# A change to a kernel

A Trainium2 kernel in Tile. Each change is traced through the code before it is run; then its result is given, and at the end why.

## The inputs

From the reference program:

~~~python
D_MODEL = 1024
BATCH = 1
SEQ = 1024
DEPTH = 1
MEM_LEN = 256
NORM_EPS = 1e-6
GDN_HEADS = 8
GDN_DK = 128
GDN_DV = 128
GDN_CONV = 4
GDN_CHUNK = 64
DIFF_HEADS = 8
DIFF_DH = 64
DIFF_Q_BLOCK = 128
MEM_HEADS = 4
MEM_DH = 256
N_BRANCH = 3
GDN_W = GDN_HEADS * GDN_DV
GDN_QKV_W = 2 * GDN_HEADS * GDN_DK + GDN_W
DIFF_W = DIFF_HEADS * 2 * DIFF_DH
MEM_W = MEM_HEADS * MEM_DH
IN_SPLITS = (GDN_QKV_W, GDN_HEADS, GDN_HEADS, GDN_W, DIFF_W, DIFF_W, DIFF_W, DIFF_W, MEM_W, MEM_W, N_BRANCH * D_MODEL)
IN_COLS = sum(IN_SPLITS)
kernel_name = "hybrid_gdn_diffattn_memxattn_gated_merge"
_drawn_inputs = setup_inputs
def setup_inputs(seed: int = 0) -> dict:
    key = jax.random.key(seed)
    ks = jax.random.split(key, 20)
    f32 = jnp.float32
    nrm = lambda k, shape, scale: jax.random.normal(k, shape, f32) * scale
    x = nrm(ks[0], (BATCH, SEQ, D_MODEL), 1.0)
    mem = nrm(ks[1], (BATCH, MEM_LEN, D_MODEL), 1.0)
    pre_norm_w = 1.0 + nrm(ks[2], (DEPTH, D_MODEL), 0.02)
    post_norm_w = 1.0 + nrm(ks[3], (DEPTH, D_MODEL), 0.02)
    w_in = nrm(ks[4], (DEPTH, D_MODEL, IN_COLS), D_MODEL ** -0.5)
    gdn_conv_w = nrm(ks[5], (DEPTH, GDN_CONV, GDN_QKV_W), GDN_CONV ** -0.5)
    gdn_a_log = jnp.log(jax.random.uniform(ks[6], (DEPTH, GDN_HEADS), f32, 1.0, 16.0))
    dt = jnp.exp(jax.random.uniform(ks[7], (DEPTH, GDN_HEADS), f32, math.log(1e-3), math.log(1e-1)))
    gdn_dt_bias = dt + jnp.log(-jnp.expm1(-dt))
    gdn_norm_w = 1.0 + nrm(ks[8], (DEPTH, GDN_DV), 0.02)
    diff_lambda = nrm(ks[9], (DEPTH, 4, DIFF_DH), 0.1)
    diff_norm_w = 1.0 + nrm(ks[10], (DEPTH, 2 * DIFF_DH), 0.02)
    mem_norm_w = 1.0 + nrm(ks[11], (DEPTH, D_MODEL), 0.02)
    w_mem_kv = nrm(ks[12], (DEPTH, D_MODEL, 2 * MEM_W), D_MODEL ** -0.5)
    w_br_gdn = nrm(ks[13], (DEPTH, GDN_W, D_MODEL), GDN_W ** -0.5)
    w_br_diff = nrm(ks[14], (DEPTH, DIFF_W, D_MODEL), DIFF_W ** -0.5)
    w_br_mem = nrm(ks[15], (DEPTH, MEM_W, D_MODEL), MEM_W ** -0.5)
    w_out = nrm(ks[16], (DEPTH, D_MODEL, D_MODEL), D_MODEL ** -0.5)
    return {"x": x, "mem": mem, "pre_norm_w": pre_norm_w, "post_norm_w": post_norm_w, "w_in": w_in, "gdn_conv_w": gdn_conv_w, "gdn_a_log": gdn_a_log, "gdn_dt_bias": gdn_dt_bias, "gdn_norm_w": gdn_norm_w, "diff_lambda": diff_lambda, "diff_norm_w": diff_norm_w, "mem_norm_w": mem_norm_w, "w_mem_kv": w_mem_kv, "w_br_gdn": w_br_gdn, "w_br_diff": w_br_diff, "w_br_mem": w_br_mem, "w_out": w_out}
def setup_inputs(seed=0):
    import zlib
    import numpy as np
    out = dict(_drawn_inputs(seed))
    spreads = {}
    factors = {'post_norm_w': 4.244,
     'gdn_norm_w': 4.863,
     'diff_lambda': 5.746,
     'diff_norm_w': 5.578,
     'mem_norm_w': 8.0}
    for name, (base, spread) in spreads.items():
        noise = np.random.default_rng([zlib.crc32(name.encode()), seed]).standard_normal(out[name].shape)
        drawn = base * np.exp(spread * noise) if base else spread * noise
        out[name] = __import__('jax').numpy.asarray(drawn.astype(out[name].dtype))
    for name, factor in factors.items():
        out[name] = (out[name] * factor).astype(out[name].dtype)
    return out
~~~

## The kernel

This version passes the check below.

~~~python
import math
from contextlib import ExitStack
import concourse.bass as bass
import concourse.tile as tile
from concourse import mybir
from concourse.masks import make_identity
from concourse._compat import with_exitstack
F32 = mybir.dt.float32
F32R = mybir.dt.float32r
AF = mybir.ActivationFunctionType
ALU = mybir.AluOpType
PSUM = bass.MemoryType.PSUM
DRAM = bass.MemoryType.DRAM
P = 128
S = 1024
D = 1024
KT = D // P
NT = S // P
H = 8
MEM = 256
EPS = 1e-6
NEG = -1.0e30
LAM_INIT = 0.8 - 0.6 * math.exp(-0.3 * 0)
C_QKV = 0
C_AB = 3072
C_Z = 3088
C_DQ = C_Z + 1024
C_DK = C_DQ + 1024
C_DV = C_DK + 1024
C_DZ = C_DV + 1024
C_MQ = C_DZ + 1024
C_MZ = C_MQ + 1024
C_G = C_MZ + 1024
def bc(ap, n):
    return ap.unsqueeze(2).to_broadcast([ap.shape[0], ap.shape[1], n])
def bm(ap, m):
    return ap.unsqueeze(1).to_broadcast([ap.shape[0], m, ap.shape[1]])
@with_exitstack
def hybrid_layer_kernel(
    ctx: ExitStack,
    tc: tile.TileContext,
    x, mem, pre_w, post_w, w_in, conv_w, a_log, dt_bias, gdn_w, lam_v, diff_w,
    mem_w, w_kv, w_bg, w_bd, w_bm, w_out, out,
):
    nc = tc.nc
    x, mem, w_in, conv_w, lam_v, w_kv, w_bg, w_bd, w_bm, w_out, out = (
        t[0] for t in (x, mem, w_in, conv_w, lam_v, w_kv, w_bg, w_bd, w_bm, w_out, out)
    )
    def pool(name, bufs=1, space=None):
        kw = {} if space is None else {"space": space}
        return tc.tile_pool(name=name, bufs=bufs, **kw)
    cp = ctx.enter_context(pool("const"))
    hp = ctx.enter_context(pool("hp"))
    yp = ctx.enter_context(pool("yp"))
    op = ctx.enter_context(pool("op"))
    wp = ctx.enter_context(pool("wp"))
    sm = ctx.enter_context(pool("sm"))
    dp = ctx.enter_context(pool("dp", space=DRAM))
    accp = ctx.enter_context(pool("accp", space=PSUM))
    sidp = ctx.enter_context(pool("sidp", space=PSUM))
    uid = [0]
    def nm(s):
        uid[0] += 1
        return f"{s}_{uid[0]}"
    def ot(shape=(P, 8, P), dt=F32):
        return op.tile(list(shape), dt, name=nm("o"), tag="o", bufs=8)
    def qt(shape=(P, S), dt=F32):
        return op.tile(list(shape), dt, name=nm("q"), tag="q", bufs=8)
    def ht():
        return hp.tile([P, D], F32R, name=nm("h"), tag="h", bufs=16)
    def yt(shape=(P, S), dt=F32):
        return yp.tile(list(shape), dt, name=nm("y"), tag="y", bufs=8)
    def acc():
        return accp.tile([P, S], F32, name=nm("acc"), tag="acc", bufs=2)
    def sd():
        return sidp.tile([P, 4, P], F32, name=nm("sd"), tag="sd", bufs=4)
    def small(shape, tag, bufs=2, dt=F32):
        return sm.tile(list(shape), dt, name=nm(tag), tag=tag, bufs=bufs)
    def cst(shape, name, dt=F32):
        return cp.tile(list(shape), dt, name=name, tag=name)
    V, A, G, T = nc.vector, nc.scalar, nc.gpsimd, nc.tensor
    ident = cst([P, P], "ident")
    make_identity(nc, ident)
    tri = cst([P, P], "tri")
    G.memset(tri, 1.0)
    G.affine_select(tri, tri, pattern=[[1, P]], compare_op=ALU.is_ge, fill=0.0, base=0, channel_multiplier=-1)
    mneg = cst([P, P], "mneg")
    G.memset(mneg, 0.0)
    G.affine_select(mneg, mneg, pattern=[[1, P]], compare_op=ALU.is_ge, fill=NEG, base=0, channel_multiplier=-1)
    ones = cst([P, P], "ones")
    G.memset(ones, 1.0)
    mhalf = cst([P, 8], "mhalf")
    G.memset(mhalf, -0.5)
    phalf = cst([P, 8], "phalf")
    G.memset(phalf, 0.5)
    NR = 96 + 8 + 8 + 1 + 1
    xts = [ot((P, D)) for _ in range(NT)]
    for t in range(3):
        nc.sync.dma_start(xts[t], x[t * P:(t + 1) * P, :])
    rows = yt([NR, P])
    nc.sync.dma_start(rows[0:96, :], conv_w.rearrange("j (t p) -> (j t) p", p=P))
    nc.sync.dma_start(rows[96:104, :], pre_w.rearrange("o (t p) -> (o t) p", p=P))
    nc.sync.dma_start(rows[104:112, :], mem_w.rearrange("o (t p) -> (o t) p", p=P))
    nc.sync.dma_start(rows[112:113, :], gdn_w)
    nc.sync.dma_start(rows[113:114, :], diff_w)
    for t in range(3, NT):
        nc.sync.dma_start(xts[t], x[t * P:(t + 1) * P, :])
    cols = cst([P, NR], "cols")
    pr = sd()
    T.transpose(pr[:, 0, :NR], rows, ident[:NR, :NR])
    V.tensor_copy(cols, pr[:, 0, :NR])
    prew = cols[:, 96:104]
    memw = cols[:, 104:112]
    gdnw = cols[:, 112:113]
    dfw = cst([P, 1], "dfw")
    V.tensor_scalar(dfw, cols[:, 113:114], 1.0 - LAM_INIT, None, op0=ALU.mult)
    def rpow(out_, in_, mul, add, half):
        t = small([P, 8], "rp", 4)
        n = in_.shape[-1]
        V.tensor_scalar(t[:, :n], in_, mul, add, op0=ALU.mult, op1=ALU.add)
        G.tensor_tensor(out_, t[:, :n], half[:, :n], op=ALU.pow)
    def wsplit(src):
        shape = list(src.shape)
        raw = wp.tile(shape, F32, name=nm("wr"), tag="wr", bufs=3)
        nc.sync.dma_start(raw, src)
        hi = wp.tile(shape, F32R, name=nm("wh"), tag="wh", bufs=2)
        A.copy(hi, raw)
        lo = wp.tile(shape, F32R, name=nm("wl"), tag="wl", bufs=2)
        V.tensor_tensor(lo, raw, hi.bitcast(F32), op=ALU.subtract)
        return hi, lo
    def wcols(w, j, col, ncol=P):
        return w[j * 512:(j + 1) * 512, col:col + ncol].rearrange("(k p) c -> p k c", p=P)
    threads = []
    def spawn(gen):
        threads.append(gen)
    def tick():
        for g in list(threads):
            if next(g, threads) is threads:
                threads.remove(g)
    def until(cond):
        while not cond():
            tick()
    def flush():
        until(lambda: not threads)
    def pause(n):
        for _ in range(n):
            yield
    def late(n, gen):
        yield from pause(n)
        yield from gen
    def gemm(w, col, hh, hl):
        ps = acc()
        for j in range(2):
            hi, lo = wsplit(wcols(w, j, col))
            for kk in range(4):
                k = 4 * j + kk
                for f in range(2):
                    sl = slice(f * 512, f * 512 + 512)
                    T.matmul(ps[:, sl], lhsT=hi[:, kk], rhs=hh[k][:, sl], start=(k == 0), stop=False)
                    T.matmul(ps[:, sl], lhsT=hi[:, kk], rhs=hl[k][:, sl], start=False, stop=False)
                for f in range(2):
                    sl = slice(f * 512, f * 512 + 512)
                    T.matmul(ps[:, sl], lhsT=lo[:, kk], rhs=hh[k][:, sl], start=False, stop=(k == 7))
                tick()
        return ps
    hh = [ht() for _ in range(KT)]
    hl = [ht() for _ in range(KT)]
    for g4 in range(2):
        xs = []
        for t4 in range(4):
            t = 4 * g4 + t4
            xt = xts[t]
            ss = small([P, 1], "ss", 4)
            A.activation(qt((P, D)), xt, AF.Square, accum_out=ss)
            rs = small([P, 1], "rs", 4)
            rpow(rs, ss, 1.0 / D, EPS, mhalf)
            V.tensor_scalar(xt, xt, rs, None, op0=ALU.mult)
            xs.append(xt)
        for k in range(KT):
            pt = sd()
            for t4 in range(4):
                T.transpose(pt[:, t4], xs[t4][:, k * P:(k + 1) * P], ident)
            sl = slice(g4 * 512, g4 * 512 + 512)
            pf = pt.rearrange("p a b -> p (a b)")
            A.activation(hh[k][:, sl], pf, AF.Copy, scale=prew[:, k:k + 1])
            V.scalar_tensor_tensor(hl[k][:, sl], pf, prew[:, k:k + 1], hh[k][:, sl].bitcast(F32),
                                   op0=ALU.mult, op1=ALU.subtract)
    os = {}
    def channels(n, o, wcol):
        res = qt()
        for b in range(2):
            pt = sd()
            for c4 in range(4):
                T.transpose(pt[:, c4], o[:, 4 * b + c4], ident)
            A.activation(res[:, b * 512:(b + 1) * 512], pt.rearrange("p a b -> p (a b)"), AF.Copy, scale=wcol)
            if b == 0:
                yield
        os[n] = res
    yscr = dp.tile([KT, P, S], F32, name="yscr")
    yh, yl = [], []
    gts = {}
    def zmul(n, zcol, tile_):
        pz = gemm(w_in, zcol + n * P, hh, hl)
        sz = tile_()
        A.activation(sz, pz, AF.Silu)
        until(lambda: n in os)
        V.tensor_tensor(os[n], os[n], sz, op=ALU.mult)
    def gate(bi, n):
        pg = gemm(w_in, C_G + bi * D + n * P, hh, hl)
        gt = xtile()
        A.activation(gt, pg, AF.Sigmoid)
        gts[n] = gt
    def branch(bi, w_b, ahead, beside=None):
        oh, ol = [], []
        for n in range(KT):
            o = os.pop(n)
            hi = yt(dt=F32R)
            A.copy(hi, o)
            lo = ot((P, S), F32R)
            V.tensor_tensor(lo, o, hi.bitcast(F32), op=ALU.subtract)
            oh.append(hi)
            ol.append(lo)
        for n in range(KT):
            if n == 4 and beside:
                spawn(beside())
            for m in range(n + ahead + 1):
                if m < KT and m >= n and m not in gts:
                    gate(bi, m)
            if bi:
                yp_ = xtile()
                nc.sync.dma_start(yp_, yscr[n])
            pb = gemm(w_b, n * P, oh, ol)
            t = gts.pop(n)
            V.tensor_tensor(t, pb, t, op=ALU.mult)
            if bi:
                G.tensor_tensor(t, t, yp_, op=ALU.add)
            if bi < 2:
                nc.sync.dma_start(yscr[n], t)
            else:
                new = (lambda: qt((P, S), F32R)) if n < 4 else ht
                hi, lo = new(), new()
                A.copy(hi, t)
                V.tensor_tensor(lo, t, hi.bitcast(F32), op=ALU.subtract)
                yh.append(hi)
                yl.append(lo)
    with ExitStack() as gx:
        gp = gx.enter_context(pool("gp"))
        def vtile(shape=(P, S), dt=F32):
            return gp.tile(list(shape), dt, name=nm("v"), tag="v", bufs=4)
        def et(shape=(P, 512), dt=F32):
            return gp.tile(list(shape), dt, name=nm("e"), tag="e", bufs=3)
        wab = et((P, KT, 2, 16), F32R)
        raw = et((P, KT, 16))
        nc.sync.dma_start(raw, w_in[:, C_AB:C_AB + 16].rearrange("(k p) c -> p k c", p=P))
        A.copy(wab[:, :, 0], raw)
        V.tensor_tensor(wab[:, :, 1], raw, wab[:, :, 0].bitcast(F32), op=ALU.subtract)
        pab = acc()
        for k in range(KT):
            for f in range(2):
                sl = slice(f * 512, f * 512 + 512)
                w2 = wab[:, k].rearrange("p a b -> p (a b)")
                T.matmul(pab[:32, sl], lhsT=w2, rhs=hh[k][:, sl], start=(k == 0), stop=False)
                T.matmul(pab[:32, sl], lhsT=w2, rhs=hl[k][:, sl], start=False, stop=(k == 7))
        ab = gp.tile([P, NT, 16], F32, name="ab")
        hdt = cst([P, 2, 8], "hdt")
        nc.sync.dma_start(hdt[:, 0], a_log.to_broadcast([P, 8]))
        nc.sync.dma_start(hdt[:, 1], dt_bias.to_broadcast([P, 8]))
        nea = cst([P, 8], "nea")
        def hc(name):
            return gp.tile([P, 8, NT], F32, name=name)
        beta, negG, negeG, eGl, eLG = (hc(n) for n in ("beta", "negG", "negeG", "eGl", "eLG"))
        gscr = dp.tile([64, P], F32, name="gscr")
        ready = set()
        def decays():
            abT = vtile((32, S))
            A.copy(abT, pab[:32])
            yield
            pt = sd()
            pv = pt.rearrange("p a b -> p (a b)")[:, :256].rearrange("p (c e) -> p c e", e=32)
            for c in range(NT):
                T.transpose(pv[:, c], abT[:, c * P:(c + 1) * P], ident[:32, :32])
            ab0 = et((P, NT, 16))
            A.copy(ab0, pv[:, :, 0:16])
            V.tensor_tensor(ab, pv[:, :, 16:32], ab0, op=ALU.add)
            A.activation(nea, hdt[:, 0], AF.Exp)
            V.tensor_scalar(nea, nea, -1.0, None, op0=ALU.mult)
            yield
            scratch = et((P, 6, 8, NT))
            gg, xa, e, s, u, acc_s = (scratch[:, n] for n in range(6))
            aT = ab[:, :, 0:8].rearrange("p c h -> p h c")
            bT = ab[:, :, 8:16].rearrange("p c h -> p h c")
            A.activation(beta, bT, AF.Exp, scale=-1.0)
            V.tensor_scalar(beta, beta, 1.0, None, op0=ALU.add)
            V.reciprocal(beta, beta)
            V.tensor_tensor(xa, aT, bc(hdt[:, 1], NT), op=ALU.add)
            V.tensor_scalar(e, xa, -1.0, None, op0=ALU.mult)
            V.tensor_tensor(e, e, xa, op=ALU.min)
            A.activation(e, e, AF.Exp)
            V.tensor_scalar(u, e, 2.0, None, op0=ALU.add)
            V.reciprocal(u, u)
            V.tensor_tensor(s, e, u, op=ALU.mult)
            V.tensor_tensor(u, s, s, op=ALU.mult)
            V.tensor_scalar(acc_s, u, 1.0 / 19, 1.0 / 17, op0=ALU.mult, op1=ALU.add)
            for n in (15, 13, 11, 9, 7, 5, 3, 1):
                V.tensor_tensor(acc_s, acc_s, u, op=ALU.mult)
                V.tensor_scalar(acc_s, acc_s, 1.0 / n, None, op0=ALU.add)
            V.tensor_tensor(acc_s, acc_s, s, op=ALU.mult)
            V.tensor_scalar(xa, xa, 0.0, None, op0=ALU.max)
            V.tensor_scalar(acc_s, acc_s, 2.0, None, op0=ALU.mult)
            V.tensor_tensor(xa, xa, acc_s, op=ALU.add)
            V.tensor_tensor(gg, xa, bc(nea, NT), op=ALU.mult)
            gflat = gg.rearrange("p h c -> p (h c)")
            yield from pause(4)
            pg = sd()
            T.matmul(pg[:, 0, :64], lhsT=tri, rhs=gflat, start=True, stop=True)
            T.matmul(pg[:, 1, :64], lhsT=ones, rhs=gflat, start=True, stop=True)
            T.matmul(pg[:64, 2, :], lhsT=gflat, rhs=tri, start=True, stop=True)
            f64 = lambda t: t.rearrange("p h c -> p (h c)")
            V.tensor_scalar(f64(negG), pg[:, 0, :64], -1.0, None, op0=ALU.mult)
            A.activation(f64(negeG), pg[:, 0, :64], AF.Exp)
            A.activation(f64(eGl), pg[:, 1, :64], AF.Exp)
            V.tensor_scalar(negeG, negeG, -1.0, None, op0=ALU.mult)
            V.tensor_tensor(f64(eLG), pg[:, 1, :64], f64(negG), op=ALU.add)
            A.activation(eLG, eLG, AF.Exp)
            gT = et((64, P))
            A.copy(gT, pg[:64, 2, :])
            nc.sync.dma_start(gscr, gT)
            ready.add("decays")
        spawn(decays())
        def conv_head(col, tile_):
            t = (col - C_QKV) // P
            ps = gemm(w_in, col, hh, hl)
            a = tile_((P, S))
            wj = lambda j: cols[:, j * 24 + t:j * 24 + t + 1]
            A.activation(a, ps, AF.Copy, scale=wj(3))
            for s_ in (1, 2, 3):
                V.scalar_tensor_tensor(a[:, s_:], ps[:, :S - s_], wj(3 - s_), a[:, s_:],
                                       op0=ALU.mult, op1=ALU.add)
            A.activation(a, a, AF.Silu)
            return a
        fj, nk = hc("fj"), hc("nk")
        lscr = [dp.tile([4, 4, 8, 32, 32], F32, name=nm("lscr")) for _ in range(2)]
        xscr = [dp.tile([2, 4, 4, 8, 32, 32], F32, name=nm("xscr")) for _ in range(2)]
        def transposed(src, b, ps):
            for c4 in range(4):
                c = 4 * b + c4
                T.transpose(ps[:, c4], src[:, c * P:(c + 1) * P], ident)
        def squares(src, ss):
            for b in range(2):
                ps = sd()
                transposed(src, b, ps)
                sq = et((P, 4, P))
                A.activation(sq, ps, AF.Square)
                V.tensor_reduce(ss[:, 4 * b:4 * b + 4], sq, axis=mybir.AxisListType.X, op=ALU.add)
                yield
        def decay(h, gm):
            nc.sync.dma_start(gm, gscr[8 * h:8 * h + 8, :].rearrange("c i -> (c i)").partition_broadcast(P))
            yield from pause(2)
            V.tensor_tensor(gm, gm, bm(mneg, 8), op=ALU.add)
            yield from pause(1)
            for c in range(8):
                A.activation(gm[:, c], gm[:, c], AF.Exp, bias=negG[:, h, c:c + 1])
        def chunk_products(b, dst, kT, rt, gm, diag=None):
            pl = sd()
            for c4 in range(4):
                cs = slice((4 * b + c4) * P, (4 * b + c4 + 1) * P)
                T.matmul(pl[:, c4], lhsT=kT[:, cs], rhs=rt[:, cs], start=True, stop=True)
            bs = slice(4 * b, 4 * b + 4)
            V.tensor_tensor(dst[:, bs], pl, gm[:, bs], op=ALU.mult)
            if diag is not None:
                tmp = et((P, 4, P))
                V.tensor_tensor(tmp, pl, bm(ident, 4), op=ALU.mult)
                V.tensor_reduce(diag[:, bs], tmp, axis=mybir.AxisListType.X, op=ALU.add)
        kT, LTs, XT, vs, qs = {}, {}, {}, {}, {}
        pre = {}
        def key(h):
            kT[h] = conv_head(C_QKV + 1024 + h * P, yt)
            spawn(key_side(h))
        def key_side(h):
            while "decays" not in ready:
                yield
            yield from pause(3)
            L = LTs[h] = ot()
            yield from decay(h, L)
            ssk = small([P, 8], "ssk")
            for b in range(2):
                chunk_products(b, L, kT[h], kT[h], L, ssk)
                yield
            V.tensor_scalar(fj[:, h], ssk, EPS, None, op0=ALU.add)
            V.reciprocal(fj[:, h], fj[:, h])
            V.tensor_tensor(fj[:, h], fj[:, h], beta[:, h], op=ALU.mult)
            G.tensor_tensor(L, L, bc(fj[:, h], P), op=ALU.mult)
            rpow(nk[:, h], ssk, 1.0, EPS, phalf)
            yield
            for b in range(4):
                sl = slice(32 * b, 32 * b + 32)
                nc.sync.dma_start(lscr[h // 4][b, h % 4].rearrange("c j i -> j c i"), L[sl, :, sl])
            ready.add(("key", h))
        def inverses(g):
            while not all(("key", 4 * g + h4) in ready for h4 in range(4)):
                yield
            nb = qt((P, 32, 32))
            xb = qt((P, 32, 32))
            yield
            nc.sync.dma_start(nb, lscr[g].rearrange("b h c j i -> (b h c) j i"))
            G.memset(xb, 0.0)
            G.memset(xb.rearrange("p i c -> p (i c)")[:, 0:1024:33], 1.0)
            tmp = yt((P, 256))
            yield from pause(2)
            for j in range(31):
                m, n = 31 - j, j + 1
                tv = tmp[:, :m * n].rearrange("p (i c) -> p i c", c=n)
                V.tensor_tensor(tv, bc(nb[:, j, j + 1:32], n), bm(xb[:, j, 0:n], m), op=ALU.mult)
                V.tensor_tensor(xb[:, j + 1:32, 0:n], xb[:, j + 1:32, 0:n], tv, op=ALU.subtract)
                if 5 < j < 26 or j % 2:
                    yield
            V.tensor_copy(nb.rearrange("p c i -> p i c"), xb)
            yield
            nc.sync.dma_start(xscr[g][0].rearrange("b h c j i -> (b h c) j i"), nb)
            nc.sync.dma_start(xscr[g][1].rearrange("b h c j i -> (b h c) j i"), xb)
            yield
            for h4 in (0, 2):
                yield from combine(g, h4)
        def combine(g, h4):
            hs = (4 * g + h4, 4 * g + h4 + 1)
            Xd = yt((P, 2, 8, 64))
            G.memset(Xd, 0.0)
            for n, h in enumerate(hs):
                XT[h] = qt((P, 8, P))
                G.memset(XT[h], 0.0)
            yield
            for n, h in enumerate(hs):
                for b in range(4):
                    sl = slice(32 * b, 32 * b + 32)
                    nc.sync.dma_start(XT[h][sl, :, sl], xscr[g][0, b, h4 + n].rearrange("c j i -> j c i"))
                    if b < 3:
                        cs = slice(32 * (b % 2), 32 * (b % 2) + 32)
                        nc.sync.dma_start(Xd[sl, n, :, cs], xscr[g][1, b, h4 + n].rearrange("c i j -> i c j"))
            yield from pause(3)
            full = lambda p_: p_.rearrange("p a b -> p (a b)")
            pair = lambda p_: full(p_).rearrange("p (n c i) -> p n c i", n=2, c=8)
            both = [(n, c, LTs[hs[n]], XT[hs[n]]) for n in range(2) for c in range(8)]
            W = et((P, 2, 8, 32))
            w0, w1 = pair(sd()), pair(sd())
            for n, c, L, X in both:
                T.matmul(w0[32:64, n, c], lhsT=L[0:32, c, 32:64], rhs=Xd[0:32, n, c, 0:32], start=True, stop=True)
                T.matmul(w1[96:128, n, c], lhsT=L[64:96, c, 96:128], rhs=Xd[64:96, n, c, 0:32], start=True, stop=True)
            V.tensor_copy(W[32:64], w0[32:64])
            A.copy(W[96:128], w1[96:128])
            yield
            x0, x1 = pair(sd()), pair(sd())
            for n, c, L, X in both:
                T.matmul(x0[0:32, n, c], lhsT=W[32:64, n, c], rhs=X[32:64, c, 32:64], start=True, stop=True)
                T.matmul(x0[32:64, n, c], lhsT=X[32:64, c, 32:64], rhs=W[32:64, n, c], start=True, stop=True)
                T.matmul(x1[64:96, n, c], lhsT=W[96:128, n, c], rhs=X[96:128, c, 96:128], start=True, stop=True)
            V.tensor_scalar(Xd[32:64, :, :, 0:32], x0[32:64], -1.0, None, op0=ALU.mult)
            for n, h in enumerate(hs):
                V.tensor_scalar(XT[h][0:32, :, 32:64], x0[0:32, n], -1.0, None, op0=ALU.mult)
                A.activation(XT[h][64:96, :, 96:128], x1[64:96, n], AF.Copy, scale=-1.0)
            yield
            W2 = yt((P, 2, 8, 64))
            half = lambda p_: full(p_).rearrange("p (c i) -> p c i", c=8)
            for n, h in enumerate(hs):
                p2 = half(sd())
                for c in range(8):
                    T.matmul(p2[64:128, c], lhsT=LTs[h][0:64, c, 64:128], rhs=Xd[0:64, n, c], start=True, stop=True)
                A.copy(W2[64:128, n], p2[64:128])
            yield
            for n, h in enumerate(hs):
                p3 = half(sd())
                for c in range(8):
                    T.matmul(p3[0:64, c], lhsT=W2[64:128, n, c], rhs=XT[h][64:128, c, 64:128], start=True, stop=True)
                V.tensor_scalar(XT[h][0:64, :, 64:128], p3[0:64], -1.0, None, op0=ALU.mult)
            yield
            ready.update(("inv", h) for h in hs)
        def val(h):
            vs[h] = conv_head(C_QKV + 2048 + h * P, vtile)
            spawn(val_side(h))
        def val_side(h):
            yield from pause(5)
            v3 = vs[h].rearrange("p (c d) -> p c d", d=P)
            for b in range(2):
                pv_ = sd()
                transposed(vs[h], b, pv_)
                bs = slice(4 * b, 4 * b + 4)
                V.tensor_tensor(v3[:, bs], pv_, bc(nk[:, h, bs], P), op=ALU.mult)
                yield
            vs[h] = v3
            ready.add(("val", h))
        def qry(h):
            qs[h] = conv_head(C_QKV + h * P, ot)
            spawn(qry_side(h))
        def qry_side(h):
            AT = ot()
            yield from decay(h, AT)
            ssq = small([P, 8], "ssq", 4)
            yield from squares(qs[h], ssq)
            eg = [et() for _ in range(2)]
            for f in range(2):
                nc.sync.dma_start(eg[f], gscr[8 * h + 4 * f:8 * h + 4 * f + 4, :].rearrange("c i -> (c i)").partition_broadcast(P))
            yield from pause(2)
            for b in range(2):
                chunk_products(b, AT, kT[h], qs[h], AT)
                A.activation(eg[b], eg[b], AF.Exp)
                yield
            for f in range(2):
                sl = slice(f * 512, f * 512 + 512)
                G.tensor_tensor(qs[h][:, sl], qs[h][:, sl], eg[f], op=ALU.mult)
            pre[h] = (AT, ssq)
            yield
            ready.add(("qry", h))
        def scan(h0):
            hs = (h0, h0 + 1)
            while not all((w, h) in ready for w in ("val", "qry", "inv") for h in hs):
                yield
            sso = {h: small([P, 8], "sso", 4) for h in hs}
            St = {}
            for c in range(8):
                cs = slice(c * P, (c + 1) * P)
                kd, So = {}, dict(St)
                pa = sd()
                for n, h in enumerate(hs):
                    if c:
                        T.matmul(pa[:, n], lhsT=kT[h][:, cs], rhs=So[h], start=True, stop=True)
                for n, h in enumerate(hs):
                    if c < 7:
                        T.transpose(pa[:, 2 + n], kT[h][:, cs], ident)
                for n, h in enumerate(hs):
                    if c:
                        V.scalar_tensor_tensor(vs[h][:, c], pa[:, n], negeG[:, h, c:c + 1], vs[h][:, c],
                                               op0=ALU.mult, op1=ALU.add)
                    if c < 7:
                        kd[h] = small([P, P], "kd", 2)
                        A.activation(kd[h], pa[:, 2 + n], AF.Copy, scale=eLG[:, h, c:c + 1])
                yield
                py = sd()
                for n, h in enumerate(hs):
                    T.matmul(py[:, n], lhsT=XT[h][:, c], rhs=vs[h][:, c], start=True, stop=True)
                yv = small([P, 2, P], "yv", 2)
                for n, h in enumerate(hs):
                    V.tensor_scalar(yv[:, n], py[:, n], fj[:, h, c:c + 1], None, op0=ALU.mult)
                yield
                if c < 7:
                    for n, h in enumerate(hs):
                        T.matmul(py[:, 2 + n], lhsT=kd[h], rhs=yv[:, n], start=True, stop=True)
                po = sd()
                for n, h in enumerate(hs):
                    if c:
                        T.matmul(po[:, n], lhsT=qs[h][:, cs], rhs=So[h], start=True, stop=False)
                    T.matmul(po[:, n], lhsT=pre[h][0][:, c], rhs=yv[:, n], start=(c == 0), stop=True)
                for n, h in enumerate(hs):
                    if c < 7:
                        St[h] = small([P, P], f"St{n}", 2)
                        if c:
                            V.scalar_tensor_tensor(St[h], So[h], eGl[:, h, c:c + 1], py[:, 2 + n],
                                                   op0=ALU.mult, op1=ALU.add)
                        else:
                            V.tensor_copy(St[h], py[:, 2 + n])
                for n, h in enumerate(hs):
                    A.copy(vs[h][:, c], po[:, n])
                    A.activation(po[:, n], po[:, n], AF.Square, accum_out=sso[h][:, c:c + 1])
                yield
            for h in hs:
                ssq = pre[h][1]
                V.tensor_scalar(ssq, ssq, P * EPS, P * EPS * EPS, op0=ALU.mult, op1=ALU.add)
                V.scalar_tensor_tensor(sso[h], sso[h], 1.0 / P, ssq, op0=ALU.mult, op1=ALU.add)
                G.tensor_tensor(sso[h], sso[h], mhalf, op=ALU.pow)
                G.tensor_tensor(vs[h], vs[h], bc(sso[h], P), op=ALU.mult)
                spawn(late(4, channels(h, vs[h], gdnw)))
        def scans():
            for h0 in range(0, H, 2):
                yield from scan(h0)
        def blocks():
            for g in range(2):
                yield from inverses(g)
        spawn(blocks())
        spawn(scans())
        for h in range(4):
            key(h)
        for h0 in (0, 2):
            for step in (val, qry):
                step(h0)
                step(h0 + 1)
        for h in range(4, 8):
            key(h)
        for h0 in (4, 6):
            for step in (val, qry):
                step(h0)
                step(h0 + 1)
        for n in range(6):
            zmul(n, C_Z, yt)
        flush()
    xp = ctx.enter_context(pool("xp"))
    def xtile():
        return xp.tile([P, S], F32, name=nm("x"), tag="x", bufs=6)
    for n in range(6, KT):
        zmul(n, C_Z, xtile)
    gate(0, 0)
    branch(0, w_bg, 1)
    base = xtile()
    ii = xp.tile([P, S], mybir.dt.int32, name="ii", tag="x", bufs=6)
    G.iota(ii, pattern=[[1, S]], base=-896, channel_multiplier=-1)
    G.tensor_copy(base, ii)
    G.tensor_scalar(base, base, 8.0, None, op0=ALU.mult)
    G.affine_select(base, base, pattern=[[-1, S]], compare_op=ALU.is_ge, fill=NEG, base=896, channel_multiplier=1)
    lv = xp.tile([P, 4, 64], F32, name="lv", tag="x", bufs=6)
    nc.sync.dma_start(lv, lam_v.rearrange("a b -> (a b)").partition_broadcast(P))
    pr2 = xp.tile([P, 2, 64], F32, name="pr2", tag="x", bufs=6)
    V.tensor_tensor(pr2[:, 0], lv[:, 0], lv[:, 1], op=ALU.mult)
    V.tensor_tensor(pr2[:, 1], lv[:, 2], lv[:, 3], op=ALU.mult)
    l2 = small([P, 2], "l2", 1)
    V.tensor_reduce(l2, pr2, axis=mybir.AxisListType.X, op=ALU.add)
    A.activation(l2, l2, AF.Exp)
    nlam = cst([P, 1], "nlam")
    V.tensor_tensor(nlam, l2[:, 1:2], l2[:, 0:1], op=ALU.subtract)
    V.tensor_scalar(nlam, nlam, LAM_INIT, None, op0=ALU.subtract)
    def copy_head(col):
        ps = gemm(w_in, col, hh, hl)
        a = xtile()
        A.copy(a, ps)
        return a
    LO, HI = slice(0, 64), slice(64, 128)
    def split_k(col):
        ps = gemm(w_in, col, hh, hl)
        res = []
        for a, b in ((LO, HI), (HI, LO)):
            t = yt(dt=F32R)
            A.copy(t[a], ps[a])
            V.tensor_tensor(t[b], ps[a], t[a].bitcast(F32), op=ALU.subtract)
            res.append(t)
        return res
    def split_q(col, h):
        ps = gemm(w_in, col, hh, hl)
        f = 2.0 ** (h + 1)
        res = []
        ql = xp.tile([P, S], F32R, name=nm("ql"), tag="x", bufs=6)
        for a, b in ((LO, HI), (HI, LO)):
            t = yt(dt=F32R)
            A.activation(t[a], ps[a], AF.Copy, scale=f)
            A.activation(t[b], ps[a], AF.Copy, scale=f)
            V.scalar_tensor_tensor(ql[a], ps[a], f, t[a].bitcast(F32), op0=ALU.mult, op1=ALU.subtract)
            res.append(t)
        return res, ql
    def diff_side(h, q2, ql, k2, vT):
        l0 = small([P, 8], "l0")
        sso = small([P, 8], "dso")
        scl = 0.125 * 2.0 ** -(h + 1)
        s, mxs = {}, {}
        def scores(i, m):
            w = (i + 1) * P
            off = 896 - i * P
            if m == 0:
                mxs[i] = small([P, 2, 2], "mx", 4)
                if w <= 512:
                    both = ot((P, 2, 512))
                    s[i] = [both[:, 0], both[:, 1]]
                else:
                    s[i] = [ot((P, S)), ot((P, S))]
            st, mx = s[i][m], mxs[i]
            r = (LO, HI)[m]
            cuts = (0, 384, w) if w == 640 else (0, w) if w <= 512 else (0, 512, w)
            for j, (u, e) in enumerate(zip(cuts, cuts[1:])):
                ps = sd().rearrange("p a b -> p (a b)")
                T.matmul(ps[:, :e - u], lhsT=q2[m][:, i * P:(i + 1) * P], rhs=k2[m][:, u:e],
                         start=True, stop=False)
                T.matmul(ps[:, :e - u], lhsT=ql[r, i * P:(i + 1) * P], rhs=k2[m][r, u:e],
                         start=False, stop=True)
                V.tensor_tensor_reduce(st[:, u:e], ps[:, :e - u], base[:, off + u:off + e], 1.0,
                                       NEG if u == 0 else mx[:, 0, m:m + 1], op0=ALU.add, op1=ALU.max,
                                       accum_out=mx[:, j, m:m + 1])
            return w > 512
        def weights(i):
            w = (i + 1) * P
            s0, s1 = s[i]
            ng = small([P, 2], "ng", 4)
            V.tensor_scalar(ng, mxs[i][:, (w - 1) // 512], -scl, None, op0=ALU.mult)
            l1 = small([P, 1], "l1", 4)
            A.activation(s0[:, :w], s0[:, :w], AF.Exp, bias=ng[:, 0:1], scale=scl, accum_out=l0[:, i:i + 1])
            A.activation(s1[:, :w], s1[:, :w], AF.Exp, bias=ng[:, 1:2], scale=scl, accum_out=l1)
            c1 = small([P, 1], "c1", 4)
            V.reciprocal(c1, l1)
            V.scalar_tensor_tensor(c1, c1, l0[:, i:i + 1], nlam, op0=ALU.mult, op1=ALU.mult)
            V.scalar_tensor_tensor(s0[:, :w], s1[:, :w], c1, s0[:, :w], op0=ALU.mult, op1=ALU.add)
        def tokens(vt, b):
            pvv = sd()
            for c4 in range(4):
                c = 4 * b + c4
                T.transpose(pvv[:, c4], vT[:, c * P:(c + 1) * P], ident)
            A.copy(vt[:, 4 * b:4 * b + 4], pvv)
        def turn(i, b):
            pT = s[i][1].rearrange("p (a b) -> p a b", b=P)
            n = min(4, i + 1 - b)
            pp = sd()
            for c4 in range(n):
                T.transpose(pp[:, c4], s[i][0][:, (b + c4) * P:(b + c4 + 1) * P], ident)
            if b == 0:
                A.copy(pT[:, b:b + n], pp[:, :n])
            else:
                V.tensor_copy(pT[:, b:b + n], pp[:, :n])
        def values(i):
            pT = s[i][1].rearrange("p (a b) -> p a b", b=P)
            po = sd()
            for c in range(i + 1):
                T.matmul(po[:, 0], lhsT=pT[:, c], rhs=vt[:, c], start=(c == 0), stop=(c == i))
            A.copy(o[:, i], po[:, 0])
            A.activation(po[:, 0], po[:, 0], AF.Square, accum_out=sso[:, i:i + 1])
        while h and ("diff", h - 1) not in ready:
            yield
        for i in range(NT + 2):
            if i < NT:
                if scores(i, 0):
                    yield
                scores(i, 1)
                weights(i)
                if i:
                    yield
            if i == 1:
                vt = ot()
                tokens(vt, 0)
                tokens(vt, 1)
                o = ot()
            if 1 <= i <= NT:
                turn(i - 1, 0)
                yield
                if i > 4:
                    turn(i - 1, 4)
                    yield
            if i >= 2:
                values(i - 2)
                if i < NT + 1:
                    yield
        V.tensor_tensor(l0, l0, l0, op=ALU.mult)
        V.tensor_scalar(l0, l0, EPS, None, op0=ALU.mult)
        V.scalar_tensor_tensor(sso, sso, 1.0 / P, l0, op0=ALU.mult, op1=ALU.add)
        G.tensor_tensor(sso, sso, mhalf, op=ALU.pow)
        G.tensor_tensor(o, o, bc(sso, P), op=ALU.mult)
        ready.add(("diff", h))
        yield from pause(5)
        yield from channels(h, o, dfw)
    mh, ml = [], []
    def mem_norm():
        mts = []
        for t in range(2):
            mt = qt((P, D))
            nc.sync.dma_start(mt, mem[t * P:(t + 1) * P, :])
            mts.append(mt)
        for _ in range(2):
            mh.append(qt((P, 4, MEM), F32R))
            ml.append(qt((P, 4, MEM), F32R))
        yield from pause(4)
        sq = qt((P, D))
        for mt in mts:
            ss = small([P, 1], "ss", 4)
            A.activation(sq, mt, AF.Square, accum_out=ss)
            rs = small([P, 1], "rs", 4)
            rpow(rs, ss, 1.0 / D, EPS, mhalf)
            yield
            V.tensor_scalar(mt, mt, rs, None, op0=ALU.mult)
            yield
        for k2 in range(4):
            pt = sd()
            for kk in range(2):
                for t in range(2):
                    T.transpose(pt[:, 2 * kk + t], mts[t][:, (2 * k2 + kk) * P:(2 * k2 + kk + 1) * P], ident)
            for kk in range(2):
                k = 2 * k2 + kk
                src = pt[:, 2 * kk:2 * kk + 2].rearrange("p a b -> p (a b)")
                A.activation(mh[k // 4][:, k % 4], src, AF.Copy, scale=memw[:, k:k + 1])
                V.scalar_tensor_tensor(ml[k // 4][:, k % 4], src, memw[:, k:k + 1],
                                       mh[k // 4][:, k % 4].bitcast(F32), op0=ALU.mult, op1=ALU.subtract)
            yield
    for h in range(H):
        k2 = split_k(C_DK + h * P)
        q2, ql = split_q(C_DQ + h * P, h)
        if h >= 2:
            zmul(h - 2, C_DZ, xtile)
        vT = copy_head(C_DV + h * P)
        spawn(diff_side(h, q2, ql, k2, vT))
    zmul(H - 2, C_DZ, xtile)
    for n in range(3):
        gate(1, n)
    zmul(H - 1, C_DZ, xtile)
    branch(1, w_bd, 1, mem_norm)
    mk = [[ot((P, 4, MEM), F32R) for _ in range(2)] for _ in range(2)]
    flush()
    for n in range(KT):
        pm = acc()
        for j in range(2):
            hi, lo = wsplit(wcols(w_kv, j, n * P))
            for kk in range(4):
                T.matmul(pm[:, :MEM], lhsT=hi[:, kk], rhs=mh[j][:, kk], start=(j + kk == 0), stop=False)
                T.matmul(pm[:, :MEM], lhsT=hi[:, kk], rhs=ml[j][:, kk], start=False, stop=False)
                T.matmul(pm[:, :MEM], lhsT=lo[:, kk], rhs=mh[j][:, kk], start=False, stop=(j == 1 and kk == 3))
        hi, lo = (t[:, n % 4] for t in mk[n // 4])
        A.copy(hi, pm[:, :MEM])
        V.tensor_tensor(lo, pm[:, :MEM], hi.bitcast(F32), op=ALU.subtract)
    mv = [[ot((P, D), F32R) for _ in range(2)] for _ in range(2)]
    for f in range(2):
        pm = acc()
        for k in range(KT):
            hi, lo = wsplit(w_kv[k * P:(k + 1) * P, D + f * 512:D + (f + 1) * 512])
            for t in range(2):
                ts_ = slice(t * P, (t + 1) * P)
                T.matmul(pm[:, t * 512:(t + 1) * 512], lhsT=mh[k // 4][:, k % 4, ts_], rhs=hi, start=(k == 0), stop=False)
                T.matmul(pm[:, t * 512:(t + 1) * 512], lhsT=mh[k // 4][:, k % 4, ts_], rhs=lo, start=False, stop=False)
                T.matmul(pm[:, t * 512:(t + 1) * 512], lhsT=ml[k // 4][:, k % 4, ts_], rhs=hi, start=False, stop=(k == 7))
        for t in range(2):
            hi, lo = (m[:, f * 512:(f + 1) * 512] for m in mv[t])
            A.copy(hi, pm[:, t * 512:(t + 1) * 512])
            V.tensor_tensor(lo, pm[:, t * 512:(t + 1) * 512], hi.bitcast(F32), op=ALU.subtract)
    def split_head(col):
        ps = gemm(w_in, col, hh, hl)
        hi, lo = yt(dt=F32R), yt(dt=F32R)
        A.copy(hi, ps)
        V.tensor_tensor(lo, ps, hi.bitcast(F32), op=ALU.subtract)
        return hi, lo
    PASSES = ((0, 0), (0, 1), (1, 0))
    def mem_side(h, q2):
        while h and ("mem", h - 1) not in ready:
            yield
        pT = [[yt(dt=F32R) for _ in range(2)] for _ in range(2)]
        pms = {}
        def scores(i2):
            ps = sd().rearrange("p (a b) c -> p a (b c)", a=2)
            for a in range(2):
                i = 2 * i2 + a
                for d in range(2):
                    n = 2 * h + d
                    for u, v in PASSES:
                        T.matmul(ps[:, a], lhsT=q2[d][u][:, i * P:(i + 1) * P], rhs=mk[n // 4][v][:, n % 4],
                                 start=(d + u + v == 0), stop=(d + u == 2))
            mx = small([P, 2], "mmx", 4)
            V.tensor_reduce(mx, ps, axis=mybir.AxisListType.X, op=ALU.max)
            V.tensor_scalar(mx, mx, -1.0 / 16, None, op0=ALU.mult)
            pm = pms[i2] = xp.tile([P, 2, MEM], F32, name=nm("pm"), tag="x", bufs=6)
            lm = small([P, 2], "lm", 4)
            for a in range(2):
                A.activation(pm[:, a], ps[:, a], AF.Exp, bias=mx[:, a:a + 1], scale=1.0 / 16,
                             accum_out=lm[:, a:a + 1])
            V.reciprocal(lm, lm)
            G.tensor_tensor(pm, pm, bc(lm, MEM), op=ALU.mult)
        def turn(i2):
            pp = sd()
            for mt in range(2):
                for a in range(2):
                    T.transpose(pp[:, 2 * mt + a], pms[i2][:, a, mt * P:(mt + 1) * P], ident)
            for mt in range(2):
                src = pp[:, 2 * mt:2 * mt + 2].rearrange("p a b -> p (a b)")
                hi, lo = (t[:, i2 * 256:(i2 + 1) * 256] for t in pT[mt])
                A.copy(hi, src)
                V.tensor_tensor(lo, src, hi.bitcast(F32), op=ALU.subtract)
        yield from pause(2)
        for i2 in range(6):
            if i2 < 4:
                scores(i2)
                yield
            if i2 >= 2:
                turn(i2 - 2)
                yield
        for d in range(2):
            r = qt()
            cs = slice(h * 256 + d * P, h * 256 + (d + 1) * P)
            for f in range(2):
                sl = slice(f * 512, f * 512 + 512)
                po = sd().rearrange("p a b -> p (a b)")
                for mt in range(2):
                    for u, v in PASSES:
                        T.matmul(po, lhsT=mv[mt][u][:, cs], rhs=pT[mt][v][:, sl],
                                 start=(mt + u + v == 0), stop=(mt + u == 2))
                A.copy(r[:, sl], po)
                yield
            os[2 * h + d] = r
        ready.add(("mem", h))
    wh, wl = [], []
    def out_half(k, f):
        sl = slice(f * 512, f * 512 + 512)
        raw = wp.tile([P, 512], F32, name=nm("wr"), tag="wr", bufs=3)
        nc.sync.dma_start(raw, w_out[k * P:(k + 1) * P, sl])
        A.copy(wh[k][:, sl], raw)
        V.tensor_tensor(wl[k][:, sl], raw, wh[k][:, sl].bitcast(F32), op=ALU.subtract)
    def out_weights():
        for k in range(4):
            wh.append(ht())
            wl.append(ht())
            for f in range(2):
                out_half(k, f)
                yield from pause(2)
    for h in range(4):
        spawn(mem_side(h, [split_head(C_MQ + h * 256 + d * P) for d in range(2)]))
        if h:
            for n in (2 * h - 2, 2 * h - 1):
                zmul(n, C_MZ, xtile)
    for n in range(2):
        gate(2, n)
    for n in (6, 7):
        zmul(n, C_MZ, xtile)
    branch(2, w_bm, 3, out_weights)
    flush()
    for k in range(4, KT):
        wh.append(yt(dt=F32R))
        wl.append(ot((P, D), F32R))
        for f in range(2):
            out_half(k, f)
    pw = xtile()
    nc.sync.dma_start(pw, post_w.to_broadcast([P, D]))
    def finish(t, po):
        ts_ = slice(t * P, (t + 1) * P)
        xr = xtile()
        nc.sync.dma_start(xr, x[ts_, :])
        res = xtile()
        rs = small([P, 1], "frs", 2)
        A.activation(res, po, AF.Square, accum_out=rs)
        rpow(rs, rs, 1.0 / D, EPS, mhalf)
        V.scalar_tensor_tensor(res, po, rs, pw, op0=ALU.mult, op1=ALU.mult)
        G.tensor_tensor(res, res, xr, op=ALU.add)
        nc.sync.dma_start(out[ts_, :], res)
    def products(po, t, ks):
        ts_ = slice(t * P, (t + 1) * P)
        for k in ks:
            for lt, rt in ((yh, wh), (yh, wl), (yl, wh)):
                for f in range(2):
                    T.matmul(po[:, f * 512:(f + 1) * 512], lhsT=lt[k][:, ts_], rhs=rt[k][:, f * 512:(f + 1) * 512],
                             start=(k == 0 and lt is yh and rt is wh), stop=(k == 7 and lt is yl))
    pos = [acc(), acc()]
    for t in range(2):
        products(pos[t], t, range(4))
    for t in range(2):
        products(pos[t], t, range(4, KT))
        finish(t, pos[t])
    for t in range(2, NT):
        po = acc()
        products(po, t, range(KT))
        finish(t, po)
_INS = ["x", "mem", "pre_norm_w", "post_norm_w", "w_in", "gdn_conv_w", "gdn_a_log", "gdn_dt_bias", "gdn_norm_w",
        "diff_lambda", "diff_norm_w", "mem_norm_w", "w_mem_kv", "w_br_gdn", "w_br_diff", "w_br_mem", "w_out"]
_OUT = (1, 1024, 1024)
def kernel(**inputs):
    import numpy as _np
    import concourse.bacc as _bacc
    from concourse.bass_utils import run_bass_kernel_spmd as _run
    nc = _bacc.Bacc("TRN2", target_bir_lowering=False, num_devices=1)
    arrays, args = {}, []
    for name in _INS:
        a = _np.ascontiguousarray(inputs[name])
        arrays[f"in_{name}_dram"] = a
        args.append(nc.dram_tensor(f"in_{name}_dram", a.shape, mybir.dt.from_np(a.dtype), kind="ExternalInput").ap())
    args.append(nc.dram_tensor("out_0_dram", _OUT, F32, kind="ExternalOutput").ap())
    with tile.TileContext(nc) as tc:
        hybrid_layer_kernel(tc, *args)
    r = _run(nc, [arrays], core_ids=[0])
    return r.results[0]["out_0_dram"]
~~~

## The check

Each version is built for the chip and then run in the instruction-level simulator with its race detector on. The run must end, and the outputs must be finite and agree with the reference within bounds. A version can fail by a data race, a semaphore race, a deadlock, NaN or inf, wrong values, a read of memory that it has not written, or a refusal by the build. The simulator fills memory that was never written with NaN and refuses most reads of bytes that still belong to an earlier tile. Tile gives a tile its slot at its first write; tiles of one tag take their slots in the order in which the code first writes them, while other ready work may be reordered; a deadlock over slots is found when the kernel is built.

## Change 1, to the kernel above

~~~diff
--- before.py
+++ after.py
@@ -271,6 +271,7 @@
         beta, negG, negeG, eGl, eLG = (hc(n) for n in ("beta", "negG", "negeG", "eGl", "eLG"))
         gscr = dp.tile([64, P], F32, name="gscr")
         ready = set()
+        blk = tri.rearrange("p (a i) -> p a i", a=4)
         def decays():
             abT = vtile((32, S))
             A.copy(abT, pab[:32])
@@ -325,6 +326,11 @@
             gT = et((64, P))
             A.copy(gT, pg[:64, 2, :])
             nc.sync.dma_start(gscr, gT)
+            G.memset(tri, 1.0)
+            G.affine_select(blk, blk, pattern=[[-32, 4], [0, 32]], compare_op=ALU.is_ge, fill=0.0, base=0,
+                            channel_multiplier=1)
+            G.affine_select(blk, blk, pattern=[[32, 4], [0, 32]], compare_op=ALU.is_ge, fill=0.0, base=31,
+                            channel_multiplier=-1)
             ready.add("decays")
         spawn(decays())
         def conv_head(col, tile_):
@@ -368,9 +374,10 @@
             bs = slice(4 * b, 4 * b + 4)
             V.tensor_tensor(dst[:, bs], pl, gm[:, bs], op=ALU.mult)
             if diag is not None:
-                tmp = et((P, 4, P))
-                V.tensor_tensor(tmp, pl, bm(ident, 4), op=ALU.mult)
-                V.tensor_reduce(diag[:, bs], tmp, axis=mybir.AxisListType.X, op=ALU.add)
+                for c4 in range(4):
+                    c = 4 * b + c4
+                    V.tensor_tensor_reduce(pl[:, c4], pl[:, c4], ident, 1.0, 0.0, op0=ALU.mult, op1=ALU.add,
+                                           accum_out=diag[:, c:c + 1])
         kT, LTs, XT, vs, qs = {}, {}, {}, {}, {}
         pre = {}
         def key(h):
@@ -436,29 +443,49 @@
                     if b < 3:
                         cs = slice(32 * (b % 2), 32 * (b % 2) + 32)
                         nc.sync.dma_start(Xd[sl, n, :, cs], xscr[g][1, b, h4 + n].rearrange("c i j -> i c j"))
+            WX = et((P, 2, 2, 4, 32))
+            Wd, Xs = WX[:, 0], WX[:, 1]
+            for n in range(2):
+                for p_ in range(2):
+                    nc.sync.dma_start(Xs[:, n, 2 * p_:2 * p_ + 2],
+                                      xscr[g][0, 2 * p_ + 1, h4 + n].rearrange("(q a) j i -> (a j) q i", a=4))
+            XB = yt((P, 8, 4, 32))
+            Lo = XB.rearrange("p g a i -> p (g a i)")[:, :512].rearrange("p (n c i) -> p n c i", n=2, c=8)
+            for n, h in enumerate(hs):
+                for p_ in range(2):
+                    ks = slice(64 * p_, 64 * p_ + 32)
+                    nc.sync.dma_start(Lo[ks, n], LTs[h][ks, :, 64 * p_ + 32:64 * p_ + 64])
             yield from pause(3)
             full = lambda p_: p_.rearrange("p a b -> p (a b)")
-            pair = lambda p_: full(p_).rearrange("p (n c i) -> p n c i", n=2, c=8)
-            both = [(n, c, LTs[hs[n]], XT[hs[n]]) for n in range(2) for c in range(8)]
-            W = et((P, 2, 8, 32))
-            w0, w1 = pair(sd()), pair(sd())
-            for n, c, L, X in both:
-                T.matmul(w0[32:64, n, c], lhsT=L[0:32, c, 32:64], rhs=Xd[0:32, n, c, 0:32], start=True, stop=True)
-                T.matmul(w1[96:128, n, c], lhsT=L[64:96, c, 96:128], rhs=Xd[64:96, n, c, 0:32], start=True, stop=True)
-            V.tensor_copy(W[32:64], w0[32:64])
-            A.copy(W[96:128], w1[96:128])
-            yield
-            x0, x1 = pair(sd()), pair(sd())
-            for n, c, L, X in both:
-                T.matmul(x0[0:32, n, c], lhsT=W[32:64, n, c], rhs=X[32:64, c, 32:64], start=True, stop=True)
-                T.matmul(x0[32:64, n, c], lhsT=X[32:64, c, 32:64], rhs=W[32:64, n, c], start=True, stop=True)
-                T.matmul(x1[64:96, n, c], lhsT=W[96:128, n, c], rhs=X[96:128, c, 96:128], start=True, stop=True)
+            Wb = et((P, 2, 2, P))
+            pq = [(p_, q) for p_ in range(2) for q in range(2)]
+            for n, h in enumerate(hs):
+                w = sd()
+                for p_, q in pq:
+                    ks, c4 = slice(64 * p_, 64 * p_ + 32), slice(4 * q, 4 * q + 4)
+                    T.matmul(w[:, 2 * p_ + q], lhsT=Lo[ks, n, c4].rearrange("p c i -> p (c i)"), rhs=Xd[ks, n, c4, 0:32],
+                             start=True, stop=True)
+                V.tensor_tensor(Wb[:, n], w[:, 0:2], bm(tri, 2), op=ALU.mult)
+                for a in range(4):
+                    sl = slice(32 * a, 32 * a + 32)
+                    A.copy(Wd[sl, n], w[sl, :, sl])
+                yield
+            V.tensor_tensor(XB, Xs.rearrange("p n g i -> p (n g) i").unsqueeze(2).to_broadcast([P, 8, 4, 32]),
+                            bm(tri, 8).rearrange("p m (a i) -> p m a i", a=4), op=ALU.mult)
+            x0 = full(sd()).rearrange("p (n c i) -> p n c i", n=2, c=8)
+            for n in range(2):
+                for p_, q in pq:
+                    c4, m = slice(4 * q, 4 * q + 4), 2 * p_ + q
+                    if p_ == 0:
+                        T.matmul(x0[32:64, n, c4], lhsT=Xs[:, n, m], rhs=Wb[:, n, q], start=True, stop=True)
+                    T.matmul(x0[64 * p_:64 * p_ + 32, n, c4], lhsT=Wd[:, n, m],
+                             rhs=XB[:, 4 * n + m].rearrange("p a i -> p (a i)"), start=True, stop=True)
             V.tensor_scalar(Xd[32:64, :, :, 0:32], x0[32:64], -1.0, None, op0=ALU.mult)
             for n, h in enumerate(hs):
                 V.tensor_scalar(XT[h][0:32, :, 32:64], x0[0:32, n], -1.0, None, op0=ALU.mult)
-                A.activation(XT[h][64:96, :, 96:128], x1[64:96, n], AF.Copy, scale=-1.0)
-            yield
-            W2 = yt((P, 2, 8, 64))
+                A.activation(XT[h][64:96, :, 96:128], x0[64:96, n], AF.Copy, scale=-1.0)
+            yield
+            W2 = XB.rearrange("p g a i -> p (g a i)").rearrange("p (n c i) -> p n c i", n=2, c=8)
             half = lambda p_: full(p_).rearrange("p (c i) -> p c i", c=8)
             for n, h in enumerate(hs):
                 p2 = half(sd())
~~~

### Trace

1. The diff, hunk by hunk.
- Hunk 1: `blk`, a [128, 4, 32] view of `tri`.
- Hunk 2: the end of `decays` rewrites `tri` on GpSimd with a memset and two `affine_select`.
- Hunk 3: the diagonal sum loses its "e" tile and becomes four `tensor_tensor_reduce`, in place on PSUM tile `pl`, accumulating into `diag[:, c]`.
- Hunk 4, `combine`: new tiles `WX`, `Wb` (tag "e", 3 slots) and `XB` (tag "y", 8 slots, also viewed as `Lo` and `W2`); new DMAs into `Xs` and `Lo`; the per-chunk matmuls become four-chunk matmuls into `w` and `x0` (tag "sd"). `W`, `w0`, `w1`, `x1` and the separate `W2` tile go.

2. The mask. The first select keeps p − 32a ≥ 0, the second 32a + 31 − p ≥ 0. Partition 40: a ≤ 1 and a ≥ 9/32, so a = 1 only. `tri` becomes block diagonal. Its triangular readers are the two matmuls into `pg`, written earlier in `decays`, so the memset is a tracked write after read. `combine` starts only after `("key", ...)`, which waits for "decays".

3. Hunk 3. One PSUM input, an SBUF second input, a 4-byte PSUM output: legal. `dst[:, bs]` is computed from `pl` on the line before, so the overwrite comes later. b = 0 fills columns 0..3 of `ssk`, b = 1 fills 4..7. Each call starts from 0.0 and gives the diagonal element, as before.

4. `Xs`. `xscr[g][0, b, h]` is [c, j, i]; with c = 4q + a the source is [(a j), q, i] = [128, 2, 32]; a steps 1024 elements and j 32, so they merge. `Xs[:, n, m]` with m = 2p_ + q holds block 2p_ + 1, chunks 4q..4q+3. All four m are written for both n.

5. `Lo` and `w`. `Lo[0:32, n]` gets `L[0:32, :, 32:64]`, `Lo[64:96, n]` gets `L[64:96, :, 96:128]`; the matmuls read only those partitions. `Xd[0:32, n, :, 0:32]` is written at b = 0, `Xd[64:96, n, :, 0:32]` at b = 2. Each output is [128 (c,i), 128 (c',col)], whose diagonal blocks are the old `W`. `Wd[sl, n]` takes `w[sl, :, sl]`, [32, 4, 32]; `Wb[:, n]` masks m = 0, 1.

6. `x0`. `Xs[:, n, m].T @ Wb[:, n, q]` gives column block a' = Xs block a' transposed times W block a', the old `x0[32:64]`. `Wd.T @ XB` gives W transposed times X, the old `x0[0:32]` and `x1[64:96]`. Every matmul has `start=True, stop=True`, all use rows 0..127, and all 512 columns of partitions 0..95 are written. `XB` overwrites `Lo` after its last read, and `W2[64:128]` overwrites `XB` after the `x0` matmuls. The arithmetic matches.

7. Banks of `w`. `sd()` is [128, 4, 128] fp32, 2 KiB a partition: one bank. The loop issues m = 0, 1 with `ks` = 0:32, then m = 2, 3 with `ks` = 64:96, all onto 128 partitions. The Trainium skill (TensorE: Matmul & The Clock Gate) says the tile row follows the operands' start partition, and that small-K matmuls in different row groups run concurrently. So m = 1 uses row tile 0 and m = 2 row tile 64. The Trainium skill (PSUM — Partial Sum Buffer) says two row tiles must not write one bank at once, and that such writes into one bank × quadrant raise a collision. Two TensorE instructions get queue order only. The removed code kept `L[0:32]` in `w0` and `L[64:96]` in `w1`, and likewise `x0` apart from `x1`; that separation is gone. No line stands between m = 1 and m = 2, and their inputs were loaded three ticks earlier. This is a bank conflict at run time.

8. Slots: a build-time deadlock would come before step 7, so the ticks are counted. Each `gemm` gives 8 ticks; threads run in list order. `key(h)` for h = 0..3 covers ticks 1-32; `key_side(3)` is spawned after tick 32. It pauses 33-35, `decay` yields at 36, 37, 38, chunks yield at 39, 40, `rpow` at 41, ready at 42. `blocks` precedes it and sees this at 43. Yields: 43; 44, 45; the j loop yields for j = 1, 3, 5, 6..25, 27, 29, which is 25 yields, ticks 46-70; copy at 71; DMAs at 72. `combine(0, 0)` writes `Xd` at 73.

9. New `combine(0, 0)`: `Xs`, `Lo` loads at 74 (yields 74-76), `w` at 77 and 78, `x0` at 79, `W2` at 80, `p3` at 81, ready at 82. `combine(0, 2)`: `Xd` 82, loads 83, `w` 86 and 87, `x0` 88, `W2` 89, `p3` 90, ready 91.

10. Tag "y", 8 slots. `kT[0..3]` stay until the scans. `tmp` ends at 70. `Xd`, `XB` of the first call end at 81. Second call: `Xd`, `XB` end at 90. `kT[4]` comes after tick 104. At most four keys plus two pairs: 8. No shortage.

11. Tag "e", 3 slots. `val(0)` 33-40, `val(1)` 41-48, `qry(0)` 49-56, `qry(1)` 57-64, `val(2)` 65-72, `val(3)` 73-80, `qry(2)` 81-88, `qry(3)` 89-96. `qry_side` spawned after tick s: `sq` at s+4, s+5; `eg` pair written at s+6, last read at s+10. Pairs: 62-66, 70-74, 94-98, 102-106. `WX` is first written at 74, before `qry_side(1)` reads its pair that tick: `WX` plus two `eg` is 3. `Wb` at 77 takes a freed slot. Both end at 79. Second call: `WX` 83-88, `Wb` 86-88; the next `sq` is at 92. Group 0 fits.

12. Group 1. `key(4..7)` covers 97-128, 96 ticks after group 0, and `blocks` is free from 91. With "decays" long ready the offsets repeat: `combine` at 169-187, `qry_side(5)` pair at 166-170, `WX` at 170. The same count of 3 holds. The scans use no "e" tile. For "y": `kT[0], kT[1]` end with `scan(0)`, about 82-106, `kT[2], kT[3]` by about 131, so four keys plus two pairs again; `zmul` tiles begin after 200.

13. Other tags. "sd": `combine` holds one tile at a time and consumes it within its tick; the scans shift by at most one tick, which leaves `py` and `pa` usage alike. Space: `WX`, `Wb` are 2 KiB, `XB` 4 KiB, equal to existing slot sizes. The 3-D `rhs=Xd[ks, n, c4, 0:32]` has 128 moving elements along the partition, with partitions from dim 0.

14. Weighing. Values, coverage and slots close. The fault left is step 7: row tiles 0 and 64 writing the same bank and quadrants of `w` back to back, first at `combine(0, 0)`, n = 0. The forecast is a PSUM bank conflict reported as a data race; a refusal at build of the same pair is the lesser possibility.

Verdict before the run: it fails with a data race (chance of passing: 22 in 100).

### Result

The version failed with a data race.

~~~text
PsumBankConflict: PSUM bank conflict (core 0): PE WRITE(sd_220_1485) and the earlier PE WRITE(sd_220_1485) both use PSUM bank 7, partitions 0-31, and nothing orders them: the earlier instruction is PE instruction #687 and engine PE is only synchronized with PE instructions through #668. PSUM collision: two Tensor Engine matmuls from different row tiles (stationary operands at SBUF partitions 0 and 64, tiling mode 32x128) write the same PSUM bank quadrant (partitions 0-127 and 0-127) without ordering. The PE array runs different row tiles of one tiling mode concurrently; on trn2 this is NRT error 1004 (PSUM_COLLISION) at 4 or more fp32 columns per matmul and silently wrong sums at 1-2 columns.
Prior Instruction I-1487 :  PE Matmult out=[dt.float32@sd_220_1485_set+128:[[512, 128], [1, 128]]] in=[dt.float32@y_210_1415_set+256:[[1024, 32], [64, 4], [1, 32]], dt.float32@y_215_1453_set+128:[[1024, 32], [1, 128]]] start_tensor_calc=True stop_tensor_calc=True tile_size=(32, 128) tile_position=(0, 0) 
Current Instruction I-1488 :  PE Matmult wait:S[DMAHW0_49]>=176 out=[dt.float32@sd_220_1485_set+256:[[512, 128], [1, 128]]] in=[dt.float32@y_210_1415_set+65536:[[1024, 32], [64, 4], [1, 32]], dt.float32@y_215_1453_set+65536:[[1024, 32], [1, 128]]] start_tensor_calc=True stop_tensor_calc=True tile_size=(32, 128) tile_position=(64, 0) 
~~~

## Trying a fix

Step 7 found this fault: sd_220_1485 is `w` for n = 0. I-1487 is m = 1 from partitions 0-31, I-1488 is m = 2 from partition 64, both in bank 7. A repair must give each row tile its own `w`; `x0` uses all 128 rows and stays.

~~~diff
--- before.py
+++ after.py
@@ -460,14 +460,18 @@
             Wb = et((P, 2, 2, P))
             pq = [(p_, q) for p_ in range(2) for q in range(2)]
-            for n, h in enumerate(hs):
+            for p_ in range(2):
                 w = sd()
-                for p_, q in pq:
-                    ks, c4 = slice(64 * p_, 64 * p_ + 32), slice(4 * q, 4 * q + 4)
-                    T.matmul(w[:, 2 * p_ + q], lhsT=Lo[ks, n, c4].rearrange("p c i -> p (c i)"), rhs=Xd[ks, n, c4, 0:32],
-                             start=True, stop=True)
-                V.tensor_tensor(Wb[:, n], w[:, 0:2], bm(tri, 2), op=ALU.mult)
+                ks = slice(64 * p_, 64 * p_ + 32)
+                for n in range(2):
+                    for q in range(2):
+                        c4 = slice(4 * q, 4 * q + 4)
+                        T.matmul(w[:, 2 * n + q], lhsT=Lo[ks, n, c4].rearrange("p c i -> p (c i)"),
+                                 rhs=Xd[ks, n, c4, 0:32], start=True, stop=True)
+                if p_ == 0:
+                    V.tensor_tensor(Wb.rearrange("p n q j -> p (n q) j"), w, bm(tri, 4), op=ALU.mult)
+                wv = w.rearrange("p (n q) j -> p n q j", n=2)
                 for a in range(4):
                     sl = slice(32 * a, 32 * a + 32)
-                    A.copy(Wd[sl, n], w[sl, :, sl])
+                    A.copy(Wd[sl, :, 2 * p_:2 * p_ + 2], wv[sl, :, :, sl])
                 yield
             V.tensor_tensor(XB, Xs.rearrange("p n g i -> p (n g) i").unsqueeze(2).to_broadcast([P, 8, 4, 32]),
~~~

Each `w` now takes four matmuls from one row tile: partition 0 in the first pass, 64 in the second, and two live tiles never share a bank. There are still two "sd" tiles and two yields, so slot order holds. `Wb` takes all four blocks of the first pass, and `Wd` keeps m = 2p_ + q. The main risk is a later fault that the stopped run hid, in `x0`, in the DMA views or in the values; the added view dimension is a small one. Chance of passing: 82 in 100.

The patched version passed the check.

The pass confirms that giving each row tile its own `w` removes the conflict and that no second fault was hidden; the patched version was not run on a chip. It cures the fault, with no added ordering wait between the two row tiles. The try's sentence that a repair must give each row tile its own `w` is too strong: an ordering wait between the two row tiles would also remove the conflict. The change stays whole, but the `Wb` product now waits for both heads' blocks. No other place needs mending: each `p2` and `p3` tile is written from one row tile.

## Why change 1 failed

The deciding rule comes from the Trainium skill (PSUM — Partial Sum Buffer): different row tiles must not write one bank × quadrant at once, even at disjoint columns. Before the change, `w0, w1 = pair(sd()), pair(sd())` gave each row tile its own bank. A chip would be harmed: the page gives the collision error from 4 fp32 columns per matmul, and these write 128 (not run on a chip).

The trace in hindsight. The forecast was right, and step 7 decided it.

Step 10 has three false counts, none changing the total of 8. "`tmp` ends at 70": j = 30 runs after the yield at j = 29, so 71. "`Xd`, `XB` of the first call end at 81": `Xd` is last read by the `p2` matmuls at 80, and likewise at 89, not 90, in the second call.

The result settles step 14's doubt: the build accepted the pair. No second fault was named, and none showed.

To carry over. When a change merges matmul outputs into fewer PSUM tiles, list the start partition of each small-K matmul's operands per tile: matmuls from different row tiles of one tiling mode that write the same quadrants need separate banks, or a wait or an explicit drain between them, even at disjoint columns.
